# A change to a kernel

A Trainium2 kernel in raw Bass. Each change is traced through the code before it is run; then its result is given, and at the end why.

## The inputs

From the reference program:

~~~python
D_MODEL = 1024
BATCH = 1
SEQ = 512
DEPTH = 1
N_HEADS = 8
QK_NOPE_DIM = 64
QK_ROPE_DIM = 32
QK_DIM = QK_NOPE_DIM + QK_ROPE_DIM
V_HEAD_DIM = 64
Q_LORA_RANK = 256
KV_LORA_RANK = 128
ROPE_THETA = 10000.0
Q_BLOCK = 128
ATTN_WIDTH = N_HEADS * V_HEAD_DIM
LRU_WIDTH = 512
LRU_BLOCKS = 4
LRU_BLOCK_DIM = LRU_WIDTH // LRU_BLOCKS
CONV_WIDTH = 4
CONV_LEFT = 2
LRU_C = 8.0
N_DIRS = 2
N_BRANCHES = 2
D_FF = -(-8 * D_MODEL // (3 * 256)) * 256
NORM_EPS = 1e-6
C_QA = Q_LORA_RANK
C_KVA = C_QA + KV_LORA_RANK
C_KR = C_KVA + QK_ROPE_DIM
C_LX = C_KR + LRU_WIDTH
C_LY = C_LX + LRU_WIDTH
D_IN = C_LY + N_BRANCHES * D_MODEL
kernel_name = 'hybrid_mla_rglru_encoder'
_drawn_inputs = setup_inputs
def setup_inputs(seed: int = 0) -> dict:
    key = jax.random.key(seed)
    ks = jax.random.split(key, 24)
    f32 = jnp.float32
    L = DEPTH
    def nrm(k, shape, fan_in):
        return jax.random.normal(k, shape, f32) * (fan_in ** -0.5)
    def gain(k, shape):
        return jnp.ones(shape, f32) + 0.01 * jax.random.normal(k, shape, f32)
    u = jax.random.uniform(ks[14], (L, N_DIRS, LRU_WIDTH), f32, 0.9, 0.999)
    a0 = u ** (1.0 / LRU_C)
    lru_lambda = jnp.log(a0) - jnp.log1p(-a0)
    return {
        'x': jax.random.normal(ks[0], (BATCH, SEQ, D_MODEL), f32),
        'norm1_g': gain(ks[1], (L, D_MODEL)),
        'w_in': nrm(ks[2], (L, D_MODEL, D_IN), D_MODEL),
        'q_a_norm_g': gain(ks[3], (L, Q_LORA_RANK)),
        'w_q_b': nrm(ks[4], (L, Q_LORA_RANK, N_HEADS * QK_DIM), Q_LORA_RANK),
        'kv_a_norm_g': gain(ks[5], (L, KV_LORA_RANK)),
        'w_kv_b': nrm(ks[6], (L, KV_LORA_RANK, N_HEADS * (QK_NOPE_DIM + V_HEAD_DIM)), KV_LORA_RANK),
        'w_o_attn': nrm(ks[7], (L, ATTN_WIDTH, D_MODEL), ATTN_WIDTH),
        'conv_w': nrm(ks[8], (L, CONV_WIDTH, LRU_WIDTH), CONV_WIDTH),
        'conv_b': 0.1 * jax.random.normal(ks[9], (L, LRU_WIDTH), f32),
        'w_rgate': nrm(ks[10], (L, N_DIRS, LRU_BLOCKS, LRU_BLOCK_DIM, LRU_BLOCK_DIM), LRU_BLOCK_DIM),
        'b_rgate': 0.1 * jax.random.normal(ks[11], (L, N_DIRS, LRU_BLOCKS, LRU_BLOCK_DIM), f32),
        'w_igate': nrm(ks[12], (L, N_DIRS, LRU_BLOCKS, LRU_BLOCK_DIM, LRU_BLOCK_DIM), LRU_BLOCK_DIM),
        'b_igate': 0.1 * jax.random.normal(ks[13], (L, N_DIRS, LRU_BLOCKS, LRU_BLOCK_DIM), f32),
        'lru_lambda': lru_lambda,
        'w_o_lru': nrm(ks[15], (L, LRU_WIDTH, D_MODEL), LRU_WIDTH),
        'w_out': nrm(ks[16], (L, D_MODEL, D_MODEL), D_MODEL),
        'norm2_g': gain(ks[17], (L, D_MODEL)),
        'w_ffn_gate': nrm(ks[18], (L, D_MODEL, D_FF), D_MODEL),
        'w_ffn_up': nrm(ks[19], (L, D_MODEL, D_FF), D_MODEL),
        'w_ffn_down': nrm(ks[20], (L, D_FF, D_MODEL), D_FF),
        'final_g': gain(ks[21], (D_MODEL,)),
    }
def setup_inputs(seed=0):
    import zlib
    import numpy as np
    out = dict(_drawn_inputs(seed))
    spreads = {}
    factors = {'norm1_g': 8.0,
     'q_a_norm_g': 30.83,
     'kv_a_norm_g': 27.721,
     'b_rgate': 7.751,
     'b_igate': 3.865,
     'norm2_g': 39.557,
     'final_g': 30.215}
    for name, (base, spread) in spreads.items():
        noise = np.random.default_rng([zlib.crc32(name.encode()), seed]).standard_normal(out[name].shape)
        drawn = base * np.exp(spread * noise) if base else spread * noise
        out[name] = __import__('jax').numpy.asarray(drawn.astype(out[name].dtype))
    for name, factor in factors.items():
        out[name] = (out[name] * factor).astype(out[name].dtype)
    return out
~~~

## The kernel

This version passes the check below. Parts that the changes do not touch are left out, as marked.

~~~python
from contextlib import ExitStack
import numpy as np
import concourse.bass as bass
from concourse import mybir
P = 128
ALU = mybir.AluOpType
ACT = mybir.ActivationFunctionType
AX_X = mybir.AxisListType.X
F32 = mybir.dt.float32
F32R = mybir.dt.float32r
D = 1024
SEQ = 512
KD = D // P
NT = SEQ // P
# ... lines 15 to 20 left out
NB = W // P
# ... lines 22 to 25 left out
HALF_FT = FT // 2
EPS = 1e-6
# ... lines 28 to 37 left out
DN_GRANULES = (HALF_FT + 1) // 2
PAIR_INC = 48
ROW_G1, ROW_G2, ROW_GQ, ROW_GKV, ROW_CW, ROW_CB, ROW_BR, ROW_BI, ROW_LAM = 0, 8, 16, 18, 19, 35, 39, 47, 55
# ... lines 41 to 48 left out
def build(nc, x, norm1_g, w_in, q_a_norm_g, w_q_b, kv_a_norm_g, w_kv_b, w_o_attn, conv_w, conv_b,
# ... lines 50 to 64 left out
    with ExitStack() as ctx:
        def sb(name, shape, dt=F32):
            return ctx.enter_context(nc.sbuf_tensor(name, shape, dt))
        def sem(name):
            return ctx.enter_context(nc.semaphore(name))
        ident = sb("ident", [P, P])
        rows = sb("rows", [64, P])
        prm = sb("prm", [P, 64])
        xt = sb("xt", [P, NT, D])
# ... lines 74 to 76 left out
        w_hi = sb("w_hi", [P, 4, 1024], F32R)
        w_lo = sb("w_lo", [P, 4, 1024], F32R)
        store = sb("store", [P, FT, SEQ])
        scr = sb("scr", [P, 18, SEQ])
# ... lines 81 to 83 left out
        yg = lru_hy
# ... lines 85 to 92 left out
        fin_g = sb("fin_g", [P, D])
        ksc = sb("ksc", [P, 4, NT, HALF])
        nwt = sb("nwt", [P, 8])
        ssq = sb("ssq", [P, 4, 8])
        mse = sb("mse", [P, 4, 8])
# ... lines 98 to 105 left out
        ps = ctx.enter_context(nc.psum_tensor("ps", [P, 8, SEQ], F32))
# ... lines 107 to 114 left out
        lru_r = [xt[:, 0:2, :].rearrange("p t (a n) -> p (t a) n", a=2), store[:, 8:12, :]]
        lru_i = [xt[:, 2:4, :].rearrange("p t (a n) -> p (t a) n", a=2), store[:, 12:16, :]]
        lru_a, lru_t = fin_g[:, 0:SEQ], fin_g[:, SEQ:2 * SEQ]
# ... lines 118 to 121 left out
        t_one = store[:, 8:10, :].rearrange("p a (b n) -> p (a b) n", b=2)
        t_two = store[:, 14:16, :].rearrange("p a (b n) -> p (a b) n", b=2)
        t_three, t_four = h32[:, 0:4, :], h32[:, 4:8, :]
        w_sum = scr[:, 8:14, :]
        part_one = [scr[:, 14, :], scr[:, 15, :]]
        part_two = [scr[:, 16, 0:256], scr[:, 16, 256:512]]
        gate_21 = scr[:, 17, 0:256]
        x_in = [sem(f"x_in{t}") for t in range(NT)]
        x_back = sem("x_back")
        g1_in, prm_in, tab_in, fin_in = sem("g1_in"), sem("prm_in"), sem("tab_in"), sem("fin_in")
        raw_in = [sem("raw_in0"), sem("raw_in1")]
        w_half = sem("w_half")
        w_ready = sem("w_ready")
        w_used = sem("w_used")
        s_ident, s_pad = sem("ident_ready"), sem("pad_ready")
        prm_t, prm_ready = sem("prm_t"), sem("prm_ready")
        ssq_ready, rms_ready, rstd_ready = sem("ssq_ready"), sem("rms_ready"), sem("rstd_ready")
        xn_ready, xT_done, h_half, h_ready = sem("xn_ready"), sem("xT_done"), sem("h_half"), sem("h_ready")
        xp_ready, xc_full, xc_half, xc_ready = (
            sem("xp_ready"), sem("xc_full"), sem("xc_half"), sem("xc_ready"))
        a_done, pa_ready, pa_norm, aT_done, aT_half, aT_ready = (
            sem("a_done"), sem("pa_ready"), sem("pa_norm"), sem("aT_done"), sem("aT_half"), sem("aT_ready"))
        lam_neg, lam_exp, decay_ready = sem("lam_neg"), sem("lam_exp"), sem("decay_ready")
        g_done, sig_ready, exp3_ready, m2_ready, mult_ready, scan_done = (
            sem("g_done"), sem("sig_ready"), sem("exp3_ready"), sem("m2_ready"), sem("mult_ready"), sem("scan_done"))
        ixc_ready, u_ready, turned, hsum_ready = sem("ixc_ready"), sem("u_ready"), sem("turned"), sem("hsum_ready")
        y_ready, rec_full, rec_half, rec_ready = (
            sem("y_ready"), sem("rec_full"), sem("rec_half"), sem("rec_ready"))
        v_done, v_ready = sem("v_done"), sem("v_ready")
        q_full, q_half, q_ready, k_half, k_ready = (
            sem("q_full"), sem("q_half"), sem("q_ready"), sem("k_half"), sem("k_ready"))
        vs_half, vs_ready = sem("vs_half"), sem("vs_ready")
        sc_done, max_ready, nb_ready, e_ready, rs_ready, p_ready = (
            sem("sc_done"), sem("max_ready"), sem("nb_ready"), sem("e_ready"), sem("rs_ready"), sem("p_ready"))
        gl_ready = sem("gl_ready")
        t_done, pt_half, pt_ready, pv_done = sem("t_done"), sem("pt_half"), sem("pt_ready"), sem("pv_done")
        oc_ready, o_ready, ot_half, ot_ready = sem("oc_ready"), sem("o_ready"), sem("ot_half"), sem("ot_ready")
        rl_done, ra_done, rl_gated, ra_gated, mg_full, mg_half, mg_ready = (
            sem("rl_done"), sem("ra_done"), sem("rl_gated"), sem("ra_gated"), sem("mg_full"), sem("mg_half"),
            sem("mg_ready"))
        wo_done, x2_ready, h2_half, h2_ready = sem("wo_done"), sem("x2_ready"), sem("h2_half"), sem("h2_ready")
        silu_ready, act_ready = sem("silu_ready"), sem("act_ready")
        h32_ready, t_full, t_half, t_split = sem("h32_ready"), sem("t_full"), sem("t_half"), sem("t_split")
        st_in = [[sem("st_in_g0"), sem("st_in_u0")], [sem("st_in_g1"), sem("st_in_u1")]]
        st_sum, st_copy, st_third, st_22, st_row, st_silu = (
            sem("st_sum"), sem("st_copy"), sem("st_third"), sem("st_22"), sem("st_row"), sem("st_silu"))
        chain_in = [sem(f"chain_in{g}") for g in range(DN_GRANULES)]
        chain_add = [sem(f"chain_add{g}") for g in range(DN_GRANULES)]
        second_in = [sem(f"second_in{g}") for g in range(DN_GRANULES)]
        second_add = [sem(f"second_add{g}") for g in range(DN_GRANULES)]
        act_half, act_split, s_made = sem("act_half"), sem("act_split"), sem("s_made")
        dn_done, res_done, yg_ready, yg_early, scale_ready, fin_left, fin_right, stored = (
            sem("dn_done"), sem("res_done"), sem("yg_ready"), sem("yg_early"), sem("scale_ready"), sem("fin_left"), sem("fin_right"),
            sem("stored"))
        dve_step = sem("dve_step")
        block = ctx.enter_context(nc.Block())
        def raw_view(kind, slot, j):
            r = raw[:, slot, :]
            if kind == "cols":
                return r.rearrange("p (k n) -> p k n", k=KD)[:, :, P * j:P * j + P]
            if kind == "a":
                return r[:, 0:4 * CA].rearrange("p (k n) -> p k n", k=4)[:, 2 * j:2 * j + 2, :]
            if kind == "wo":
                return r.rearrange("p (k n) -> p k n", k=4)[:, :, 256 * j:256 * j + 256]
            if kind == "k":
                return r[:, 1024:1024 + P]
            if kind == "v":
                return r[:, 0:512]
            return r[:, 1024 * j:1024 * j + 1024]
        def split_view(w, kind, slot):
            s = w[:, slot, :]
            if kind == "cols":
                return s.rearrange("p (k n) -> p k n", k=KD)
            if kind == "a":
                return s[:, 0:2 * CA].rearrange("p (k n) -> p k n", k=2)
            if kind == "wo":
                return s.rearrange("p (k n) -> p k n", k=4)
            if kind == "k":
                return s[:, 0:P]
            if kind == "v":
                return s[:, 0:512]
            return s
        def q_views(w, slot):
            src = raw[:, 0, 0:2 * QK].rearrange("p (k n) -> p k n", k=2)
            dst = w[:, slot, 0:2 * P].rearrange("p (k n) -> p k n", k=2)
# ... lines 207 to 228 left out
        def split_hi(act, t0, dt=0):
            kind = kind_of(t0)
            if t0 % 2 == 0:
                act.wait_ge(raw_in[t0 // 2 % 2], dt * (PAIR_INC // 4) + PAIR_INC * (t0 // 4 + 1))
            if t0 >= 4:
                act.wait_ge(w_used, dt + t0 - 3)
            if kind == "q":
                for dst, src in q_views(w_hi, t0 % 4):
                    last = nc.scalar.activation(dst, src, ACT.Copy)
            else:
                last = nc.scalar.activation(split_view(w_hi, kind, t0 % 4), raw_view(kind, t0 // 2 % 2, t0 % 2), ACT.Copy)
            last.then_inc(w_half, tiles_in(t0))
        def split_lo(dve, t0, dt=0):
            kind = kind_of(t0)
            dve.wait_ge(w_half, dt + t0 + tiles_in(t0))
            if kind == "q":
                for (dst, src), (hi, _) in zip(q_views(w_lo, t0 % 4), q_views(w_hi, t0 % 4)):
                    last = nc.vector.tensor_tensor(dst, src, hi.bitcast(F32), ALU.subtract)
            else:
                last = nc.vector.tensor_tensor(split_view(w_lo, kind, t0 % 4), raw_view(kind, t0 // 2 % 2, t0 % 2),
                                               split_view(w_hi, kind, t0 % 4).bitcast(F32), ALU.subtract)
            last.then_inc(w_ready, tiles_in(t0))
# ... lines 251 to 288 left out
        DN_BANK = (0, 2, 4, 0, 2, 0, 6)
        def dn_n(m, g):
            return DN_GRANULES * m + g
# ... lines 292 to 355 left out
        def _(sync):
# ... lines 357 to 430 left out
            with sync.Fori(1, STEPS // 2) as j:
                for par in range(2):
                    for m in range(2):
                        sync.wait_ge(w_ready, st_count("fg"[m], j, par - 2))
# ... lines 435 to 438 left out
            for g in range(DN_GRANULES):
                if g < 4:
                    sync.wait_ge(w_ready, st_count("fg"[g // 2], STEPS // 2 - 1, 0))
                else:
                    sync.wait_ge(w_ready, st_count("e", STEPS // 2 - 1, 1))
                sync.dma_start(dn_chain(g), down_block(0, 0, g)).then_inc(chain_in[g], 16)
            for g in range(DN_GRANULES):
                sync.wait_ge(w_ready, T_DN + dn_n(0, g) + 1)
                sync.dma_start(dn_second(g), down_block(1, 0, g)).then_inc(second_in[g], 16)
            for g in range(DN_GRANULES):
                sync.wait_ge(w_ready, T_DN + dn_n(2, g) + 1)
                sync.wait_ge(second_in[g], 16)
                sync.dma_start(dn_second(g), down_block(1, 1, g)).then_inc(second_in[g], 16)
            for t in range(NT):
                for c in range(2):
                    col = slice(512 * c, 512 * c + 512)
                    sync.wait_ge(fin_right if c else fin_left, t + 1)
                    sync.dma_start(out_v[:, t, col], xt[:, t, col]).then_inc(stored, 16)
            sync.wait_ge(stored, 16 * 2 * NT)
        @block.gpsimd
        def _(pool):
            nc.gpsimd.memset(ident[:, :], 0.0).then_inc(s_ident, 1)
            pool.wait_ge(s_ident, 1)
            nc.gpsimd.affine_select(out=ident[:, :], in_=ident[:, :], compare_op=ALU.not_equal, fill=1.0,
                                    base=0, pattern=[[-1, P]], channel_multiplier=1).then_inc(s_ident, 1)
# ... lines 464 to 471 left out
            def decayed_input(h, d, n, count):
                pool.wait_ge(ixc_ready, count)
# ... lines 474 to 491 left out
            with pool.Fori(0, NB - 1) as n:
# ... lines 493 to 496 left out
                nc.gpsimd.tensor_tensor(lru_r[0][:, n, :], lru_r[0][:, n, :], lru_h[:, n, :], ALU.add).then_inc(hsum_ready, 1)
# ... lines 498 to 505 left out
            def add_block(m, n, r, c):
                for g in range(DN_GRANULES):
                    pool.wait_ge(w_ready, T_DN + dn_n(m, g) + 1)
                    pool.wait_ge(chain_add[g] if n else chain_in[g], 16 * max(n, 1))
                    nc.gpsimd.dma_start(dn_chain(g), down_block(r, c, g), accum_op=ALU.add).then_inc(chain_add[g], 16)
# ... lines 511 to 513 left out
            for g in range(DN_GRANULES):
                pool.wait_ge(w_ready, T_DN + dn_n(4, g) + 1)
                pool.wait_ge(second_in[g], 32)
                nc.gpsimd.dma_start(dn_second(g), down_block(0, 1, g), accum_op=ALU.add).then_inc(second_add[g], 16)
            pool.wait_ge(fin_in, 16)
            pool.wait_ge(w_ready, T_DN + dn_n(5, 3) + 1)
            for t, c in ((0, 0), (0, 1), (1, 0), (1, 1), (2, 1), (3, 1)):
                col = slice(512 * c, 512 * c + 512)
                pool.wait_ge(res_done, rows_done(t, c))
                nc.gpsimd.tensor_tensor(yg[:, 2 * t + c, :], xt[:, t, col], fin_g[:, col], ALU.mult).then_inc(yg_early, 1)
        @block.scalar
        def _(act):
            act.dma_start(rows[ROW_G1:ROW_G1 + KD, :], norm1_g[0].rearrange("(n p) -> n p", p=P)).then_inc(g1_in, 16)
            act.wait_ge(s_ident, 2)
            nc.scalar.activation(nwt[:, 7:8], ident[:, 0:1], ACT.Sqrt)
            sums = [0]
            def square_sum(src, r, t, junk, scale=1.0):
                if sums[0] > 1:
                    act.wait_ge(ssq_ready, sums[0] - 1)
                sums[0] += 1
                nc.scalar.activation(junk, src, ACT.Square, scale=scale, accum_out=ssq[:, r, t:t + 1]).then_inc(ssq_ready, 1)
            def root(r, t, n, count):
                act.wait_ge(rms_ready, count)
                nc.scalar.activation(rstd[:, r, t:t + n], rms[:, r, t:t + n], ACT.Sqrt).then_inc(rstd_ready, 1)
            def norm_hi(row, base, half, n0, count):
                tok = slice(256 * half, 256 * half + 256)
                for b in range(KD // 2):
                    act.wait_ge(xT_done, n0 + 4 * half + b + 1)
                    for j in range(2):
                        d = 2 * b + j
                        nc.scalar.activation(hT_hi[:, d, tok], ps[:, base + b, 256 * j:256 * j + 256], ACT.Copy,
                                             scale=prm[:, row + d:row + d + 1]).then_inc(count, 1)
            act.wait_ge(x_in[0], 16)
            square_sum(xt[:, 0, :], 0, 0, sq_junk[:, 0, :], scale=float(D) ** -0.5)
            act.wait_ge(x_in[1], 16)
            square_sum(xt[:, 1, 0:512], 0, 1, sq_junk[:, 1, 0:512], scale=float(D) ** -0.5)
            root(0, 0, 2, 1)
            split_hi(act, 0)
            act.wait_ge(prm_ready, 1)
            norm_hi(ROW_G1, 4, 0, 0, h_half)
            split_hi(act, 1)
            for t in (2, 3):
                act.wait_ge(x_in[t], 16)
                square_sum(xt[:, t, :], 0, t, sq_junk[:, t % 2, :])
            root(0, 2, 2, 2)
            split_hi(act, 2)
            split_hi(act, 3)
            norm_hi(ROW_G1, 4, 1, 0, h_half)
            act.wait_ge(lam_neg, 1)
            nc.scalar.activation(sp[:, 1, :], sp[:, 0, :], ACT.Exp).then_inc(lam_exp, 1)
            act.wait_ge(s_pad, 1)
            for n in range(NB):
                tile_used(act, T_X + n)
                nc.scalar.activation(xp[:, n, LEFT:LEFT + SEQ], ps[:, n, :], ACT.Copy).then_inc(xp_ready, 1)
                split_hi(act, T_A + n)
            for n in range(NB):
                act.wait_ge(xc_full, n + 1)
                nc.scalar.activation(f_hi[:, FXC + n, :], xc[:, n, :], ACT.Copy).then_inc(xc_half, 1)
                if n == 0:
                    split_hi(act, T_G0)
                if n in (2, 3):
                    split_hi(act, T_Y + n - 2)
            def gate_sigmoids(d, part, blocks=range(NB)):
                for n in blocks:
                    gates_done(act, d, part, n)
                    b = gate_bank(d, part, n)
                    col = (ROW_BI if part else ROW_BR) + NB * d + n
                    src = ps[:, b, ::-1] if d else ps[:, b, :]
                    nc.scalar.activation((lru_i if part else lru_r)[d][:, n, :], src, ACT.Sigmoid,
                                         bias=prm[:, col:col + 1]).then_inc(sig_ready, 1)
# ... lines 584 to 593 left out
            for m in range(3):
                act.wait_ge(aT_done, m + 1)
                nc.scalar.activation(f_hi[:, FQA + m, :], ps[:, 4 + m, :], ACT.Copy,
                                     scale=prm[:, ROW_GQ + m:ROW_GQ + m + 1]).then_inc(aT_half, 1)
            act.wait_ge(aT_done, 4)
            nc.scalar.activation(f_hi[NOPE:P, FK, :], ps[NOPE:P, 7, :], ACT.Copy).then_inc(aT_half, 1)
# ... lines 600 to 609 left out
            def decay_block(d, n):
                col, r = n + NB * d, lru_r[d][:, n, :]
                nc.scalar.activation(lru_a, r, ACT.Exp, scale=decay[:, 1, bass.ds(col, 1)])
                nc.scalar.activation(lru_t, r, ACT.Tanh, scale=decay[:, 0, bass.ds(col, 1)])
                nc.scalar.activation(r, r, ACT.Exp, scale=decay[:, 2, bass.ds(col, 1)]).then_inc(exp3_ready, 1)
            def k_hi(h, odd):
                tile_used(act, h * 4 + T_HEAD + 1 - odd)
                nc.scalar.activation(f_hi[0:NOPE, FK, :], ps[NOPE * odd:NOPE * odd + NOPE, 1, :], ACT.Copy).then_inc(k_half, 1)
            def q_hi(h):
                act.wait_ge(q_full, h + 1)
                nc.scalar.activation(f_hi[:, FQ, :], q_f[:, :], ACT.Copy).then_inc(q_half, 1)
            def rec_hi(n):
                act.wait_ge(rec_full, n + 1)
                nc.scalar.activation(f_hi[:, FREC + n, :], lru_h[:, n, :], ACT.Copy).then_inc(rec_half, 1)
            def o_hi(n):
                nc.scalar.activation(f_hi[:, FO + n, :], o_t[:, n, :], ACT.Copy).then_inc(ot_half, 1)
            def head(h, h0, d, last=False):
# ... lines 627 to 640 left out
                nc.scalar.activation(store[:, h * 2, :], ps[:, 2, :], ACT.Tanh, scale=0.5).then_inc(gl_ready, 1)
# ... lines 642 to 645 left out
                for kt in range(NT):
# ... lines 647 to 649 left out
                    nc.scalar.activation(f_hi[:, FPT + kt % 2, :], ps[:, 4 + kt, :], ACT.Copy).then_inc(pt_half, 1)
# ... lines 651 to 707 left out
            for d in range(KD):
                nc.scalar.activation(h32[:, d, :], ps[:, d // 2, 256 * (d % 2):256 * (d % 2) + 256], ACT.Copy,
                                     scale=prm[:, ROW_G2 + d:ROW_G2 + d + 1]).then_inc(h32_ready, 1)
# ... lines 711 to 721 left out
            def down_hi(n):
# ... lines 723 to 735 left out
                nc.scalar.activation(dn_split(w_hi, n), dn_source(m, g), ACT.Copy).then_inc(w_half, 1)
            def block_hi(tile, j, par, first=False):
# ... lines 738 to 746 left out
                nc.scalar.activation(st_split(w_hi, tile), st_source(par, tile), ACT.Copy).then_inc(w_half, 1)
# ... lines 748 to 750 left out
            def t_hi(q, src, count):
                act.wait_ge(t_full, count)
                nc.scalar.activation(t_block(f_hi, q), src, ACT.Copy).then_inc(t_half, 1)
            def keep(dst, bank, col):
                nc.scalar.activation(dst, ps[:, bank, col:col + 256], ACT.Copy).then_inc(st_copy, 1)
# ... lines 756 to 819 left out
            def last_square(t, c):
                act.wait_ge(res_done, rows_done(t, c))
                square_sum(xt[:, t, 512 * c:512 * c + 512], 3, 2 * t + c, scr[:, 15 + 2 * (sums[0] % 2), :],
                           scale=float(D) ** -0.5)
            def last_scale(t):
                act.wait_ge(scale_ready, scales_made(t))
                gained_wait(act, t, 0)
                nc.scalar.activation(xt[:, t, 0:512], yg[:, 2 * t, :], ACT.Copy, scale=rstd[:, 3, t:t + 1]).then_inc(fin_left, 1)
            for g in range(DN_GRANULES):
                down_hi(dn_n(6, g))
                act_hi(dn_n(6, g))
                if g < 2:
                    last_square(g, 0)
                    last_square(g, 1)
                if g == 4:
                    root(3, 0, 2, NT + 4)
            last_square(2, 1)
            last_square(3, 1)
            last_scale(0)
            last_scale(1)
            for t in (2, 3):
                last_square(t, 0)
                root(3, t, 1, NT + 3 + t)
                last_scale(t)
        @block.vector
        def _(dve):
            steps = [0]
            def link(ins):
                steps[0] += 1
                ins.then_inc(dve_step, 1)
                dve.wait_ge(dve_step, steps[0])
            def mean(r, t, n, width, ssq_count):
                dve.wait_ge(ssq_ready, ssq_count)
                link(nc.vector.tensor_scalar(mse[:, r, t:t + n], ssq[:, r, t:t + n], 1.0 / width, EPS, ALU.mult, ALU.add))
            def inverse(r, t, n):
                nc.vector.reciprocal(rms[:, r, t:t + n], mse[:, r, t:t + n]).then_inc(rms_ready, 1)
            def refine(r, t, n, rstd_count, done=None):
                y, m, z = rstd[:, r, t:t + n], mse[:, r, t:t + n], nwt[:, 0:n]
                dve.wait_ge(rstd_ready, rstd_count)
                if n == 1:
                    link(nc.vector.scalar_tensor_tensor(z, y, m, y, ALU.mult, ALU.mult))
                else:
                    link(nc.vector.tensor_tensor(z, y, y, ALU.mult))
                    link(nc.vector.tensor_tensor(z, z, m, ALU.mult))
                link(nc.vector.tensor_scalar(z, z, -0.5, 1.5, ALU.mult, ALU.add))
                ins = nc.vector.tensor_tensor(y, y, z, ALU.mult)
                if done is None:
                    link(ins)
                else:
                    ins.then_inc(done, 1)
            def norm_begin(r, t, ssq_count):
                mean(r, t, 1, D, ssq_count)
                inverse(r, t, 1)
            def norm_end(r, t, dst, rstd_count):
                refine(r, t, 1, rstd_count)
                nc.vector.tensor_scalar(dst, xt[:, t, :], rstd[:, r, t:t + 1], None, ALU.mult).then_inc(xn_ready, 1)
            def norm_lo(row, base, half, count, done):
                tok = slice(256 * half, 256 * half + 256)
                for b in range(KD // 2):
                    dve.wait_ge(count, KD * half + 2 * b + 2)
                    for j in range(2):
                        d = 2 * b + j
                        nc.vector.scalar_tensor_tensor(
                            hT_lo[:, d, tok], ps[:, base + b, 256 * j:256 * j + 256], prm[:, row + d:row + d + 1],
                            hT_hi[:, d, tok].bitcast(F32), ALU.mult, ALU.subtract).then_inc(done, 1)
            dve.wait_ge(prm_t, 1)
            nc.vector.tensor_copy(prm[:, ROW_G1:ROW_G1 + KD], ps[:, 7, 0:KD]).then_inc(prm_ready, 1)
            dve.wait_ge(x_in[1], 16)
            link(nc.vector.scalar_tensor_tensor(sq_junk[:, 1, 512:D], xt[:, 1, 512:D], 1.0 / D, xt[:, 1, 512:D],
                                                ALU.mult, ALU.mult, accum_out=ssq[:, 0, 4:5]))
            dve.wait_ge(ssq_ready, 1)
            nc.vector.tensor_scalar(mse[:, 0, 0:1], ssq[:, 0, 0:1], EPS, None, ALU.add)
            dve.wait_ge(ssq_ready, 2)
            link(nc.vector.scalar_tensor_tensor(mse[:, 0, 1:2], ssq[:, 0, 1:2], EPS, ssq[:, 0, 4:5], ALU.add, ALU.add))
            for half in range(2):
                if half:
                    mean(0, 2, 2, D, 4)
                inverse(0, 2 * half, 2)
                refine(0, 2 * half, 2, half + 1)
                for t in (2 * half, 2 * half + 1):
                    nc.vector.tensor_scalar(xt[:, t, :], xt[:, t, :], rstd[:, 0, t:t + 1], None, ALU.mult).then_inc(xn_ready, 1)
                split_lo(dve, 2 * half)
                if half:
                    split_lo(dve, 3)
                norm_lo(ROW_G1, 4, half, h_half, h_ready)
                if not half:
                    split_lo(dve, 1)
            dve.wait_ge(prm_t, 2)
            nc.vector.tensor_copy(prm[:, KD:N_ROWS], ps[:, 7, KD:N_ROWS]).then_inc(prm_ready, 1)
            dve.wait_ge(prm_ready, 2)
            lam = prm[:, ROW_LAM:ROW_LAM + 8]
            nc.vector.scalar_tensor_tensor(sp[:, 0, :], lam, -1.0, lam, ALU.mult, ALU.min).then_inc(lam_neg, 1)
            for n in range(NB):
                dve.wait_ge(xp_ready, n + 1)
                tap = [prm[:, ROW_CW + NB * j + n:ROW_CW + NB * j + n + 1] for j in range(TAPS)]
                link(nc.vector.tensor_scalar(xc[:, n, :], xp[:, n, 0:SEQ], tap[0], prm[:, ROW_CB + n:ROW_CB + n + 1],
                                             ALU.mult, ALU.add))
                for j in range(1, TAPS):
                    ins = nc.vector.scalar_tensor_tensor(xc[:, n, :], xp[:, n, j:j + SEQ], tap[j], xc[:, n, :],
                                                         ALU.mult, ALU.add)
                    if j < TAPS - 1:
                        link(ins)
                    else:
                        ins.then_inc(xc_full, 1)
                split_lo(dve, T_A + n)
            for n in range(NB):
                dve.wait_ge(xc_half, n + 1)
                nc.vector.tensor_tensor(f_lo[:, FXC + n, :], xc[:, n, :], f_hi[:, FXC + n, :].bitcast(F32),
                                        ALU.subtract).then_inc(xc_ready, 1)
# ... lines 929 to 970 left out
            for m in range(3):
                dve.wait_ge(aT_half, m + 1)
                nc.vector.scalar_tensor_tensor(f_lo[:, FQA + m, :], ps[:, 4 + m, :], prm[:, ROW_GQ + m:ROW_GQ + m + 1],
                                               f_hi[:, FQA + m, :].bitcast(F32), ALU.mult, ALU.subtract).then_inc(aT_ready, 1)
            dve.wait_ge(aT_half, 4)
            nc.vector.tensor_tensor(f_lo[NOPE:P, FK, :], ps[NOPE:P, 7, :], f_hi[NOPE:P, FK, :].bitcast(F32),
                                    ALU.subtract).then_inc(aT_ready, 1)
# ... lines 978 to 989 left out
            def qk_lo(h, odd):
# ... lines 991 to 993 left out
                nc.vector.tensor_tensor(f_lo[0:NOPE, FK, :], ps[NOPE * odd:NOPE * odd + NOPE, 1, :],
                                        f_hi[0:NOPE, FK, :].bitcast(F32), ALU.subtract).then_inc(k_ready, 1)
                dve.wait_ge(q_half, h + 1)
                nc.vector.tensor_tensor(f_lo[:, FQ, :], q_f[:, :], f_hi[:, FQ, :].bitcast(F32),
                                        ALU.subtract).then_inc(q_ready, 1)
            def rec_lo(n):
                dve.wait_ge(rec_half, n + 1)
                nc.vector.tensor_tensor(f_lo[:, FREC + n, :], lru_h[:, n, :], f_hi[:, FREC + n, :].bitcast(F32),
                                        ALU.subtract).then_inc(rec_ready, 1)
            def o_lo(n):
                dve.wait_ge(ot_half, n + 1)
                nc.vector.tensor_tensor(f_lo[:, FO + n, :], o_t[:, n, :], f_hi[:, FO + n, :].bitcast(F32),
                                        ALU.subtract).then_inc(ot_ready, 1)
# ... lines 1007 to 1094 left out
            def residual_1(t, c):
                w_out_done(dve, c, t)
                part = xt[:, t, 512 * c:512 * c + 512]
# ... lines 1098 to 1135 left out
            def to_rows(m, t0, c, op, count, rows=range(2)):
                if m < 6:
                    dve.wait_ge(w_used, T_DN + dn_n(m + 1, 0))
                if count:
                    dve.wait_ge(res_done, count)
                for i in rows:
                    if m == 6:
                        dve.wait_ge(dn_done, i + 1)
                    part = xt[:, t0 + i, 512 * c:512 * c + 512]
                    nc.vector.tensor_tensor(part, part, ps[:, DN_BANK[m] + i, :], op).then_inc(res_done, 1)
# ... lines 1146 to 1160 left out
            def sums(m, j, par):
# ... lines 1162 to 1187 left out
            def row(m, j, par):
                st_used(dve, "fg"[m], j, par)
                nc.vector.tensor_tensor(part_one[m], part_one[m], ps[:, 4 * par + 2 * m + 1, :], ALU.add).then_inc(st_row, 1)
            def step(j, par, first=False, last=False):
# ... lines 1192 to 1194 left out
                if first:
# ... lines 1196 to 1198 left out
                    nc.vector.tensor_tensor(t_four, h32[:, 4:8, :], t_two, ALU.subtract).then_inc(t_full, 1)
# ... lines 1200 to 1203 left out
                if not first and not last:
                    dve.wait_ge(w_ready, st_count("e", j, par))
                    sums(0, nj, npar)
                block_lo("f", j, par)
                if first:
                    t_lo(3, t_four)
                    corner(0, j, par)
                    dve.wait_ge(w_ready, st_count("e", j, par))
# ... lines 1212 to 1244 left out
            dve.wait_ge(h32_ready, KD)
# ... lines 1246 to 1253 left out
            nc.vector.tensor_tensor(t_three, t_two, h32[:, 0:4, :], ALU.subtract).then_inc(t_full, 1)
# ... lines 1255 to 1266 left out
            def gained(t, c):
                col = slice(512 * c, 512 * c + 512)
                dve.wait_ge(res_done, rows_done(t, c))
                nc.vector.tensor_tensor(yg[:, 2 * t + c, :], xt[:, t, col], fin_g[:, col], ALU.mult).then_inc(yg_ready, 1)
            def last_mean(t, n, count):
                dve.wait_ge(ssq_ready, 4 * NT + count)
                halves = ssq[:, 3, 2 * t:2 * t + 2 * n].rearrange("p (t c) -> p t c", c=2)
                link(nc.vector.scalar_tensor_tensor(mse[:, 3, t:t + n], halves[:, :, 0], EPS, halves[:, :, 1],
                                                    ALU.add, ALU.add))
                inverse(3, t, n)
            def last_scale(t):
                dve.wait_ge(scale_ready, scales_made(t))
                gained_wait(dve, t, 1)
                nc.vector.tensor_scalar(xt[:, t, 512:D], yg[:, 2 * t + 1, :], rstd[:, 3, t:t + 1], None,
                                        ALU.mult).then_inc(fin_right, 1)
# ... lines 1282 to 1284 left out
            for n in range(2, 7 * DN_GRANULES):
                m, g = divmod(n, DN_GRANULES)
                down_lo(n)
                act_lo(n)
                if m < 4:
                    next_sum(m, g)
                if 0 < m < 6 and g == 4:
                    sums_to_rows(m - 1)
                if m == 6 and g == 2:
                    to_rows(5, 2, 1, ALU.subtract, 4)
                    last_mean(0, 2, 4)
            refine(3, 0, 2, NT + 4, done=scale_ready)
            to_rows(5, 2, 0, ALU.add, 0)
            last_scale(0)
            last_scale(1)
            for t in (2, 3):
                to_rows(6, 2, 0, ALU.add, 12 + t, (t - 2,))
                gained(t, 0)
                last_mean(t, 1, 5 + t)
                refine(3, t, 1, NT + 3 + t, done=scale_ready)
                last_scale(t)
        @block.tensor
        def _(pe):
            def cols_tile(t0, dt, bank, ks=range(KD)):
                wh = split_view(w_hi, "cols", t0 % 4)
                wl = split_view(w_lo, "cols", t0 % 4)
                if 0 in ks:
                    pe.wait_ge(w_ready, dt + t0 + 1)
                for k in ks:
                    last = product(ps[:, bank, :], wh[:, k, :], wl[:, k, :], hT_hi[:, k, :], hT_lo[:, k, :],
                                   k == 0, k == KD - 1)
                return last
            def used(ins, n=1):
                ins.then_inc(w_used, n)
            pe.wait_ge(s_ident, 2)
            pe.wait_ge(g1_in, 16)
            nc.tensor.transpose(ps[:, 7, 0:KD], rows[0:KD, :], ident[0:KD, 0:KD]).then_inc(prm_t, 1)
            def transpose_half(src, count, half, base):
                for j in range(2):
                    t = 2 * half + j
                    pe.wait_ge(xn_ready, count + t + 1)
                    for d in range(KD):
                        col = 256 * (d % 2) + P * j
                        ins = nc.tensor.transpose(ps[:, base + d // 2, col:col + P], src[:, t, P * d:P * d + P], ident[:, :])
                        if j and d % 2:
                            ins.then_inc(xT_done, 1)
            def half_tile(t0, bank, half, h_sem=None):
                tok = slice(256 * half, 256 * half + 256)
                wh, wl = split_view(w_hi, "cols", t0 % 4), split_view(w_lo, "cols", t0 % 4)
                pe.wait_ge(w_ready, t0 + 1)
                for k in range(KD):
                    if h_sem is not None:
                        pe.wait_ge(h_sem, KD * half + k + 1)
                    last = product(ps[:, bank, tok], wh[:, k, :], wl[:, k, :], hT_hi[:, k, tok], hT_lo[:, k, tok],
                                   k == 0, k == KD - 1)
                return last
            def norm_and_tiles(src, count, base, t0, bank, h_sem):
                for j in range(4):
                    half_tile(t0 + j, bank + j, 0, h_sem if not j else None)
                    if j == 1:
                        transpose_half(src, count, 1, base)
                for j in range(4):
                    used(half_tile(t0 + j, bank + j, 1, h_sem if not j else None))
                    if j == 0:
                        pe.wait_ge(prm_in, 16 * 8)
                        nc.tensor.transpose(ps[:, 7, 0:N_ROWS], rows[0:N_ROWS, :],
# ... lines 1351 to 1357 left out
            for n in range(4):
                t0 = T_A + n
                pe.wait_ge(w_ready, t0 + 1)
                wh, wl = split_view(w_hi, "a", t0 % 4), split_view(w_lo, "a", t0 % 4)
                for kk in range(2):
                    k = 2 * n + kk
                    for t in range(NT):
                        tok = slice(P * t, P * t + P)
# ... lines 1366 to 1370 left out
            def lru_gates(d, t0):
                pe.wait_ge(w_ready, t0 + tiles_in(t0))
                for part in range(2):
                    for n in range(NB):
# ... lines 1375 to 1382 left out
                        col = slice(512 * part + P * n, 512 * part + P * n + P)
# ... lines 1384 to 1403 left out
            pe.wait_ge(w_ready, T_V + 1)
            for t in range(NT):
                tok = slice(P * t, P * t + P)
# ... lines 1407 to 1413 left out
            def q_and_k(h, odd):
                dt = h * 4
                pe.wait_ge(w_ready, dt + T_HEAD + 1 + odd)
                for k in range(2):
                    col = slice(P * k, P * k + P)
# ... lines 1419 to 1423 left out
                pe.wait_ge(w_ready, dt + T_HEAD + 2)
# ... lines 1425 to 1455 left out
            def head(h, odd, more=True):
# ... lines 1457 to 1461 left out
                for t in SCORES:
                    tok = slice(P * t, P * t + P)
# ... lines 1464 to 1510 left out
            def w_out_product(n, kk, t):
                k, c, slot, wcol = 2 * (n % 4) + kk, n // 4, (T_OUT + n) % 4, slice(512 * kk, 512 * kk + 512)
                tok = slice(P * t, P * t + P)
                return product(ps[:, 4 * c + t, :], hT_hi[:, k, tok], hT_lo[:, k, tok],
                               w_hi[:, slot, wcol], w_lo[:, slot, wcol], k == 0, k == KD - 1)
            for n in range(4):
                pe.wait_ge(w_ready, T_OUT + n + 1)
                for kk in range(2):
                    k = 2 * n + kk
                    pe.wait_ge(mg_ready, k + 1)
                    if k == 0:
                        pe.wait_ge(rl_gated, KD)
# ... lines 1523 to 1527 left out
            pe.wait_ge(ra_gated, KD)
            for t in range(NT):
# ... lines 1530 to 1532 left out
                for n in range(4, 8):
                    if t == 0:
                        pe.wait_ge(w_ready, T_OUT + n + 1)
# ... lines 1536 to 1541 left out
            for j in range(4):
                pe.wait_ge(x2_ready, NT + j + 1)
                half_tile(T_FFN + j, 4 + j, 0, h2_ready if not j else None)
                if j == 2:
                    pe.wait_ge(h32_ready, KD)
# ... lines 1547 to 1563 left out
            def step(j, par, first=False):
# ... lines 1565 to 1568 left out
                def weights(tile):
                    pe.wait_ge(w_ready, st_count(tile, j, par))
# ... lines 1571 to 1596 left out
                    weights(tile)
                    pe.wait_ge(st_copy, copies + 4 + 2 * m)
                    h_product(right[m], tile, 0, h_22, False)
                    if first and not m:
                        pe.wait_ge(t_split, 4)
                    pe.wait_ge(st_22, j * 4 + 2 * par + m + 1)
                    used(t_product(total[m], tile, 1, 3, False))
            step(0, 0, first=True)
            step(0, 1)
            with pe.Fori(1, STEPS // 2) as j:
                for par in range(2):
                    step(j, par)
            def down(n, rows=range(2)):
                m, g = divmod(n, DN_GRANULES)
                pe.wait_ge(w_ready, T_DN + n + 1)
                pe.wait_ge(act_split, n + 1)
                for k in range(dn_tiles(g)):
                    for i in rows:
                        dst, tok, col = ps[:, DN_BANK[m] + i, :], slice(256 * k + P * i, 256 * k + P * i + P), (
                            slice(512 * k, 512 * k + 512))
                        first, end = m in (0, 1, DN_A12, DN_A22) and not g and not k, g == DN_GRANULES - 1
                        nc.tensor.matmul(dst, f_lo[:, n % 8, tok], w_hi[:, n % 4, col], start=first, stop=False,
                                         skip_group_check=True)
                        nc.tensor.matmul(dst, f_hi[:, n % 8, tok], w_lo[:, n % 4, col], start=False, stop=False,
                                         skip_group_check=True)
                        last = nc.tensor.matmul(dst, f_hi[:, n % 8, tok], w_hi[:, n % 4, col], start=False, stop=end,
                                                skip_group_check=True)
                return last
            for m in range(6):
                if m == 0:
                    pe.wait_ge(act_ready, 3 * STEPS - 1)
                elif m == DN_A12:
                    pe.wait_ge(act_ready, 3 * STEPS + 2)
                elif m > 2:
                    pe.wait_ge(res_done, (2, 4, 8)[m - 3])
                for g in range(DN_GRANULES):
                    used(down(dn_n(m, g)))
            for g in range(2):
                used(down(dn_n(6, g)))
            for i in range(2):
                for g in range(2, DN_GRANULES):
                    last = down(dn_n(6, g), (i,))
                last.then_inc(dn_done, 1)
_INS = ["x", "norm1_g", "w_in", "q_a_norm_g", "w_q_b", "kv_a_norm_g", "w_kv_b", "w_o_attn", "conv_w", "conv_b",
        "w_rgate", "b_rgate", "w_igate", "b_igate", "lru_lambda", "w_o_lru", "w_out", "norm2_g", "w_ffn_gate",
        "w_ffn_up", "w_ffn_down", "final_g"]
def kernel(**inputs):
    import concourse.bacc as _bacc
    from concourse.bass_utils import run_bass_kernel_spmd as _run
    nc = _bacc.Bacc("TRN2", target_bir_lowering=False, num_devices=1, dynamic_dma_scratch_size=4096)
    arrays, args = {}, []
    tab_q, tab_k = rope_constants()
    for name, a in [(n, inputs[n]) for n in _INS] + [("rope_q", tab_q), ("rope_k", tab_k)]:
        a = np.ascontiguousarray(a)
        arrays[f"in_{name}_dram"] = a
        args.append(nc.dram_tensor(f"in_{name}_dram", a.shape, mybir.dt.from_np(a.dtype), kind="ExternalInput").ap())
    args.append(nc.dram_tensor("out_dram", (1, SEQ, D), F32, kind="ExternalOutput").ap())
# ... lines 1654 to 1656 left out
~~~

## The check

Each version is built for the chip and then run in the instruction-level simulator with its race detector on. The run must end, and the outputs must be finite and agree with the reference within bounds. A version can fail by a data race, a semaphore race, a deadlock, NaN or inf, wrong values, a read of memory that it has not written, or a refusal by the build. The simulator fills memory that was never written with NaN and refuses most reads of bytes that still belong to an earlier tile.

## Change 1, to the kernel above

~~~diff
--- before.py
+++ after.py
@@ -837,10 +837,15 @@
             last_square(3, 1)
             last_scale(0)
             last_scale(1)
-            for t in (2, 3):
-                last_square(t, 0)
-                root(3, t, 1, NT + 3 + t)
-                last_scale(t)
+            last_square(2, 0)
+            root(3, 2, 1, NT + 5)
+            last_scale(2)
+            for q in range(2):
+                act.wait_ge(res_done, 16 + q)
+                square_sum(xt[:, 3, 256 * q:256 * q + 256], 3, 0 if q else 6, scr[:, 15 + 2 * (sums[0] % 2), 0:256],
+                           scale=float(D) ** -0.5)
+            root(3, 3, 1, NT + 6)
+            last_scale(3)
         @block.vector
         def _(dve):
             steps = [0]
@@ -1297,12 +1302,24 @@
             to_rows(5, 2, 0, ALU.add, 0)
             last_scale(0)
             last_scale(1)
-            for t in (2, 3):
-                to_rows(6, 2, 0, ALU.add, 12 + t, (t - 2,))
-                gained(t, 0)
-                last_mean(t, 1, 5 + t)
-                refine(3, t, 1, NT + 3 + t, done=scale_ready)
-                last_scale(t)
+            to_rows(6, 2, 0, ALU.add, 14, (0,))
+            gained(2, 0)
+            last_mean(2, 1, 7)
+            refine(3, 2, 1, NT + 5, done=scale_ready)
+            last_scale(2)
+            for q in range(2):
+                part = xt[:, 3, 256 * q:256 * q + 256]
+                dve.wait_ge(dn_done, 2 + q)
+                nc.vector.tensor_tensor(part, part, ps[:, DN_BANK[6] + 1, 256 * q:256 * q + 256], ALU.add).then_inc(res_done, 1)
+            dve.wait_ge(res_done, 17)
+            nc.vector.tensor_tensor(yg[:, 6, :], xt[:, 3, 0:512], fin_g[:, 0:512], ALU.mult).then_inc(yg_ready, 1)
+            dve.wait_ge(ssq_ready, 4 * NT + 8)
+            link(nc.vector.scalar_tensor_tensor(mse[:, 3, 4:5], ssq[:, 3, 7:8], EPS, ssq[:, 3, 6:7], ALU.add, ALU.add))
+            dve.wait_ge(ssq_ready, 4 * NT + 9)
+            link(nc.vector.tensor_tensor(mse[:, 3, 3:4], mse[:, 3, 4:5], ssq[:, 3, 0:1], ALU.add))
+            inverse(3, 3, 1)
+            refine(3, 3, 1, NT + 6, done=scale_ready)
+            last_scale(3)
         @block.tensor
         def _(pe):
             def cols_tile(t0, dt, bank, ks=range(KD)):
@@ -1606,14 +1623,14 @@
             with pe.Fori(1, STEPS // 2) as j:
                 for par in range(2):
                     step(j, par)
-            def down(n, rows=range(2)):
+            def down(n, rows=range(2), part=slice(0, 512)):
                 m, g = divmod(n, DN_GRANULES)
                 pe.wait_ge(w_ready, T_DN + n + 1)
                 pe.wait_ge(act_split, n + 1)
                 for k in range(dn_tiles(g)):
                     for i in rows:
-                        dst, tok, col = ps[:, DN_BANK[m] + i, :], slice(256 * k + P * i, 256 * k + P * i + P), (
-                            slice(512 * k, 512 * k + 512))
+                        dst, tok, col = ps[:, DN_BANK[m] + i, part], slice(256 * k + P * i, 256 * k + P * i + P), (
+                            slice(512 * k + part.start, 512 * k + part.stop))
                         first, end = m in (0, 1, DN_A12, DN_A22) and not g and not k, g == DN_GRANULES - 1
                         nc.tensor.matmul(dst, f_lo[:, n % 8, tok], w_hi[:, n % 4, col], start=first, stop=False,
                                          skip_group_check=True)
@@ -1633,9 +1650,14 @@
                     used(down(dn_n(m, g)))
             for g in range(2):
                 used(down(dn_n(6, g)))
-            for i in range(2):
-                for g in range(2, DN_GRANULES):
-                    last = down(dn_n(6, g), (i,))
+            for g in range(2, DN_GRANULES):
+                last = down(dn_n(6, g), (0,))
+            last.then_inc(dn_done, 1)
+            for g in range(2, DN_GRANULES - 2):
+                down(dn_n(6, g), (1,))
+            for c in range(2):
+                for g in range(DN_GRANULES - 2, DN_GRANULES):
+                    last = down(dn_n(6, g), (1,), slice(256 * c, 256 * c + 256))
                 last.then_inc(dn_done, 1)
 _INS = ["x", "norm1_g", "w_in", "q_a_norm_g", "w_q_b", "kv_a_norm_g", "w_kv_b", "w_o_attn", "conv_w", "conv_b",
         "w_rgate", "b_rgate", "w_igate", "b_igate", "lru_lambda", "w_o_lru", "w_out", "norm2_g", "w_ffn_gate",
~~~

### Trace

1. The hunks in order.
 - ACT tail: t = 2 is unrolled. For t = 3, two 256-column squares go to `ssq` columns 6 and 0, gated by `res_done` 16 and 17, followed by a root at NT + 6.
 - DVE tail: t = 2 is unrolled. Row 3 is added in two 256-column pieces gated by `dn_done` 2 and 3. A gain into `yg[:, 6]` follows, then a two-step mean through `mse[:, 3, 4]`.
 - PE `down`: a column `part` is added, narrowing `dst` and `col`.
 - PE tail: row 0 is finished first, then row 1 for g = 2, 3. Granules 4 and 5 then run in two column halves, each with a `dn_done` increment.

2. Sizes. D_FF is 11 * 256 = 2816, so FT = 22, HALF_FT = 11 and DN_GRANULES = 6. The last granules are therefore 4 and 5. `DN_BANK[6]` = 6, so row 0 uses bank 6 and row 1 uses bank 7.

3. Do the column halves drop or repeat any product? For row 1, g = 0 and 1 run at full width through `used(down(dn_n(6, g)))`. Then g = 2 and 3 run at full width, and g = 4 and 5 run once for columns 0:256 and once for 256:512. Weight columns are `512 * k + part.start` to `512 * k + part.stop`, so for k = 1 and c = 1 they are 768:1024, which matches destination 256:512. Every product occurs once. `first` needs `not g and not k`, so no late half issues a start that clears bank 7's written bits. The arithmetic is complete.

4. Are the operands still present for the second half? Stream entries n = 38 to 41 (m = 6, g = 2..5) occupy weight slots 2, 3, 0, 1 and activation slots 6, 7, 0, 1. They are distinct and nothing comes after entry 41. Re-reading g = 4 after g = 5 is safe.

5. `res_done` counts. The old row-2 call waits for 14 and the old row-3 call for 15. After row 2 the value is 15, and the two pieces make 16 and 17. ACT waits `res_done, 16 + q`, giving 16 for columns 0:256 and 17 for columns 256:512. DVE waits 17 before reading all 512 columns for the gain. The earlier m = 5 writes to row 3 were covered by the wait for 14 in `to_rows(6, 2, 0, ALU.add, 14, (0,))`. These counts agree with the data.

6. `ssq_ready` counts. The final squares are (0,0), (0,1), (1,0), (1,1), (2,1), (3,1), (2,0), giving 4 * NT + 7. The new pieces give 8 and 9. At 8, `ssq` columns 7 and 6 are both written, because (3,1) was sixth. The first link reads exactly those. At 9, column 0 holds the second piece. Both pieces use the scale `D ** -0.5`, and EPS is added once, so the mean is right.

7. Can ACT overwrite `ssq` column 0 while DVE still needs it for t = 0? DVE reads it in `last_mean(0, 2, 4)` and links that instruction before `inverse`. ACT passed `root(3, 0, 2, NT + 4)`, which waits on `rms_ready`, before reaching this square. That wait closes it.

8. `mse[:, 3, 4:5]` lies inside the width of 8. It is written with `link` before the second tensor_tensor reads it, and that one is linked before `inverse`. The same-engine read-after-write warning in the Trainium skill's VectorE page is met by these waits. `rms_ready` and `rstd_ready` go to NT + 5 for t = 2 and NT + 6 for t = 3, one increment each. The junk buffer alternates between slots 15 and 17, and `square_sum` waits for the count before the previous sum, so the writer two sums back is complete.

9. `yg_ready` gets one increment for `yg[:, 6, :]`, as `gained(3, 0)` gave. `scale_ready` gets one per refine. The new instructions keep the number that `last_scale(3)` depends on, though `gained_wait` itself is left out. No wait here lacks a producer: `dn_done` reaches 1, 2, 3 from PE alone.

10. Now the PSUM access order in bank 7. PE finishes c = 0 with g = 5 and increments `dn_done` to 2. It then enters c = 1 with `dst = ps[:, 7, 256:512]` on all 128 partitions. The waits inside `down` are `w_ready` and `act_split`, both already satisfied for n = 40 and 41. Nothing makes PE wait for DVE. Granule 4 has two tiles and granule 5 one, so nine matmuls follow.

11. Meanwhile DVE passes `dve.wait_ge(dn_done, 2)` and reads `ps[:, DN_BANK[6] + 1, 0:256]`, which is bank 7 on the same partitions. Do disjoint columns help? The Trainium skill's PSUM page says a TensorE write and a VectorE read in one bank and quadrant collide even at disjoint columns, and it asks for guarding by bank × quadrant. Both accesses cover all four quadrants.

12. Could another dependency order them? The read needs only `dn_done` 2, while the c = 1 matmuls need nothing from this read. The DVE chain for t = 2 includes ACT round trips and may delay the read past the matmuls in time, but that is timing and not a semaphore edge. In the old tail `dn_done` 1 released bank 6 while PE wrote bank 7, and `dn_done` 2 came after all bank 7 writes, so no such overlap existed. The second piece waits for `dn_done` 3, after the last matmul, and is clean.

13. Weighing. Arithmetic, counters, slot reuse and the split mean all close. The one fault found is the unordered pair in bank 7: PE's second-half matmuls against DVE's read of the first half. The bytes are disjoint, so values would survive in a purely byte-based model. A detector that follows banks should report the conflict. The forecast is a race through a PSUM bank conflict, with some doubt because delay may hide the overlap.

Verdict before the run: it fails with a data race (chance of passing: 27 in 100).

### Result

The version failed with a data race.

~~~text
PsumBankConflict: PSUM bank conflict (core 0): DVE READ(ps) and the earlier PE WRITE(ps) both use PSUM bank 7, partitions 0-31, and nothing orders them: the earlier instruction is PE instruction #4015 and engine DVE is only synchronized with PE instructions through #4006.
Prior Instruction I-6712 :  PE Matmult out=[dt.float32@ps_set+3840:[[4096, 128], [1, 256]]] in=[dt.float32r@w_hi_set+1280:[[4096, 128], [1, 256]], dt.float32r@f_hi_set+640:[[4096, 128], [1, 128]]] start_tensor_calc=False stop_tensor_calc=True tile_size=(128, 128) tile_position=(0, 0)  update:S[dn_done]++1
Current Instruction I-3500 : DVE TensorTensor wait:S[dn_done]>=2 out=[dt.float32@xt_set+3072:[[4096, 128], [1, 256]]] in=[dt.float32@xt_set+3072:[[4096, 128], [1, 256]], dt.float32@ps_set+3584:[[4096, 128], [1, 256]]] op=AluOpType.add  update:S[res_done]++1
~~~

## Trying a fix

Steps 10 to 12 found this: PE #4015, the last c = 1 matmul (ps+3840, bank 7), is unordered with the DVE add reading ps+3584 after `dn_done` 2, covered only through #4006. Right columns need another bank; making PE wait would give up the overlap.

~~~diff
--- before.py
+++ after.py
@@ -1311,5 +1311,5 @@
                 part = xt[:, 3, 256 * q:256 * q + 256]
                 dve.wait_ge(dn_done, 2 + q)
-                nc.vector.tensor_tensor(part, part, ps[:, DN_BANK[6] + 1, 256 * q:256 * q + 256], ALU.add).then_inc(res_done, 1)
+                nc.vector.tensor_tensor(part, part, ps[:, DN_BANK[6] + 1 - 2 * q, 256 * q:256 * q + 256], ALU.add).then_inc(res_done, 1)
             dve.wait_ge(res_done, 17)
             nc.vector.tensor_tensor(yg[:, 6, :], xt[:, 3, 0:512], fin_g[:, 0:512], ALU.mult).then_inc(yg_ready, 1)
@@ -1630,5 +1630,5 @@
                 for k in range(dn_tiles(g)):
                     for i in rows:
-                        dst, tok, col = ps[:, DN_BANK[m] + i, part], slice(256 * k + P * i, 256 * k + P * i + P), (
+                        dst, tok, col = ps[:, DN_BANK[m] + i - (2 if part.start else 0), part], slice(256 * k + P * i, 256 * k + P * i + P), (
                             slice(512 * k + part.start, 512 * k + part.stop))
                         first, end = m in (0, 1, DN_A12, DN_A22) and not g and not k, g == DN_GRANULES - 1
@@ -1650,10 +1650,13 @@
                     used(down(dn_n(m, g)))
             for g in range(2):
-                used(down(dn_n(6, g)))
+                down(dn_n(6, g), (0,))
+                down(dn_n(6, g), (1,), slice(0, 256))
+                used(down(dn_n(6, g), (1,), slice(256, 512)))
             for g in range(2, DN_GRANULES):
                 last = down(dn_n(6, g), (0,))
             last.then_inc(dn_done, 1)
             for g in range(2, DN_GRANULES - 2):
-                down(dn_n(6, g), (1,))
+                for c in range(2):
+                    down(dn_n(6, g), (1,), slice(256 * c, 256 * c + 256))
             for c in range(2):
                 for g in range(DN_GRANULES - 2, DN_GRANULES):
~~~

Bank 7 now takes only left columns, complete at `dn_done` 2; right columns accumulate in bank 5 from granule 0, each bank with its own start. Each granule still increments `w_used` once. The risk is reuse of bank 5 after m = 2: its reads are likely `res_done` increments 5 and 6, which PE's wait for 8 before m = 5 covers. The left-out `sums_to_rows` leaves some doubt, but the counts make a pass likely. Chance of passing: 88 in 100.

The patched version passed the check.

The pass confirms that the fault is cured: bank 7 is complete when its left columns are released. It also bears out the reuse of bank 5, which rested on left-out lines; no chip run was made. The whole change stays, but row 1 takes two half-width passes in every granule. "Each granule still increments `w_used` once" is false: for m = 6 only granules 0 and 1 call `used`.

## Why change 1 failed

The deciding rule is in the Trainium skill's PSUM page: accesses from two engines conflict per bank × quadrant, whatever the columns. Before the change, DVE read row 3 only after all writes to its bank. By that page, a chip raises `PSUM_COLLISION` and mostly returns wrong read data if the accesses overlap; a delay of the read orders nothing.

The trace in hindsight. The forecast was right. Step 11 decided it, by asking whether disjoint columns are enough; steps 10 and 12 supplied the missing edge. The failing run settles step 13's doubt: the detector follows banks and is not put off by the possible delay. Step 9 left `gained_wait` open because its body is left out, and step 10's tile counts rest on `dn_tiles`, also left out, though the message bears them out. The failing run did not test all the counts in steps 5 to 8; the patched version keeps those waits and increments, and it passed as a whole.

To carry over. When a matmul output is split by columns so that a consumer can start early, check whether the remaining matmuls write the same PSUM bank and quadrants as the released part. A semaphore for the finished columns does not order the read against them. Accumulating the later columns in another free bank from the first product on removes the conflict and keeps the early start.
